# A change to a kernel

A Trainium2 kernel in raw Bass. Each change is traced through the code before it is run; then its result is given, and at the end why.

## The inputs

From the reference program:

~~~python
D_MODEL = 2048
BATCH = 1
SEQ = 256
DEPTH = 2
D_MIX = D_MODEL
EPS = 1e-6
SWA_HEAD_DIM = 64
SWA_HEADS = D_MIX // 2 // SWA_HEAD_DIM
SWA_KV_HEADS = 4
SWA_GROUP = SWA_HEADS // SWA_KV_HEADS
SWA_WIDTH = SWA_HEADS * SWA_HEAD_DIM
SWA_KV_WIDTH = SWA_KV_HEADS * SWA_HEAD_DIM
WINDOW = 128
ROT_DIM = SWA_HEAD_DIM // 4
ROPE_THETA = 500000.0
SG_WIDTH = D_MIX // 4
SG_GROUPS = 8
SG_GROUP_DIM = SG_WIDTH // SG_GROUPS
SG_CHUNK = 128
GLA_HEADS = 4
GLA_WIDTH = D_MIX // 4
GLA_DV = GLA_WIDTH // GLA_HEADS
GLA_DK = GLA_DV // 2
GLA_KEY_WIDTH = GLA_HEADS * GLA_DK
GLA_GATE_RANK = 16
GLA_GATE_TAU = 16.0
GLA_CHUNK = 64
IN_SIZES = (SWA_WIDTH, SWA_KV_WIDTH, SWA_KV_WIDTH,
            SG_WIDTH, SG_WIDTH,
            GLA_KEY_WIDTH, GLA_KEY_WIDTH, GLA_WIDTH,
            GLA_GATE_RANK,
            D_MIX)
IN_PROJ_WIDTH = SWA_WIDTH + 2 * SWA_KV_WIDTH + 2 * SG_WIDTH + 2 * GLA_KEY_WIDTH + GLA_WIDTH + GLA_GATE_RANK + D_MIX
CHUNK = 64
Q_BLOCK = 128
HA = 8
HB = 4
def setup_inputs(seed=0):
    out = dict(first_inputs(seed))
    for name, value in second_inputs(seed + 1).items():
        if name != "x":
            out[name + "_2"] = value
    return out
def setup_inputs(seed=0):
    import zlib
    import numpy as np
    out = dict(_drawn_inputs(seed))
    spreads = {}
    factors = {'swa_sinks': 7.861,
     'sg_ln_g': 6.328,
     'sg_ln_b': 8.0,
     'gla_b_gate': 3.141,
     'gla_norm_g': 2.973,
     'attn_norm_2': 3.655,
     'q_a_norm_2': 8.0,
     'kv_a_norm_2': 8.0,
     'lambda_q1_2': 7.929,
     'lambda_q2_2': 3.064,
     'lambda_k2_2': 3.648,
     'diff_subln_2': 5.616,
     'rel_bias_2': 7.268,
     'final_norm_2': 2.797}
    for name, (base, spread) in spreads.items():
        noise = np.random.default_rng([zlib.crc32(name.encode()), seed]).standard_normal(out[name].shape)
        drawn = base * np.exp(spread * noise) if base else spread * noise
        out[name] = __import__('jax').numpy.asarray(drawn.astype(out[name].dtype))
    for name, factor in factors.items():
        out[name] = (out[name] * factor).astype(out[name].dtype)
    return out
~~~

## The kernel

This version passes the check below. Parts that the changes do not touch are left out, as marked.

~~~python
from contextlib import ExitStack
import math
import numpy as np
import concourse.bass as bass
from concourse import mybir
F32 = mybir.dt.float32
F32R = mybir.dt.float32r
I32 = mybir.dt.int32
ACT = mybir.ActivationFunctionType
ALU = mybir.AluOpType
AX = mybir.AxisListType
P = 128
TOK = 2
D = 2048
KC = D // P
DEPTH = 2
# ... lines 17 to 21 left out
COLS = 512
HD = 64
QH, KVH = 16, 4
C_Q, C_K, C_V, C_SU, C_SV, C_CQ, C_CK, C_CV, C_CG, C_Z = 0, 1024, 1280, 1536, 2048, 2560, 2816, 3072, 3584, 3600
W1 = 5648
SGG, SGD = 8, 64
GH, GDK, GDV, RANK = 4, 64, 128, 16
LEVELS = 7
HALF = 8
C_CQ2, C_CKV, C_KR, C_QB, C_KB, C_VB, C_QC, C_KC, C_VC = 0, 384, 512, 576, 1088, 1600, 2112, 2624, 3136
W2 = 3648
HA, NOPE, ROPE, VA = 8, 128, 64, 128
# ... lines 34 to 85 left out
        return self.n[sem.name]
    def so_far(self, sem):
        return self.n.get(sem.name, 0)
class Job:
# ... lines 90 to 95 stand in the diff
        self.groups = [(k, min(per, chunks - k)) for k in range(0, chunks, per)]
def build(nc, io):
    ctx = ExitStack()
    with ctx:
# ... lines 100 to 119 left out
        hT_hi = sb("hT_hi", [P, KC, 2 * P], F32R)
        hT_lo = sb("hT_lo", [P, KC, 2 * P], F32R)
# ... lines 122 to 129 left out
        cols1 = sb("cols1", [P, DEPTH, 90])
        mod = sb("mod", [P, DEPTH, 3 * KC])
        cols2 = sb("cols2", [P, DEPTH, 36])
        c_col = sb("c_col", [P, KC])
        minus_half = sb("minus_half", [P, 8])
        stat = sb("stat", [P, 64])
# ... lines 136 to 145 left out
        proj = A1("proj", [P, TOK, W1])
# ... lines 147 to 150 left out
        hcol = A1("hcol", [P, KC])
        gcol = A1("gcol", [P, KC])
# ... lines 153 to 170 left out
        sgw = A1("sgw", [P, SGG, P])
        sgln = A1("sgln", [P, 2, COLS])
        gq = A1k("gq", [P, 2, 2, 2 * P])
        qlev = A1k("qlev", [P, 2, 2, 2 * P])
# ... lines 175 to 180 stand in the diff
        A2 = Area(work_at)
        proj2 = A2("proj2", [P, TOK, W2])
        qm = A2("qm", [P, TOK, HA * (NOPE + ROPE)])
# ... lines 184 to 186 left out
        probs2 = A2("probs2", [P, 2, COLS])
# ... lines 188 to 208 left out
        junk_m = A2m("junk_m", [P, COLS])
# ... lines 210 to 215 left out
        ps = ctx.enter_context(nc.psum_tensor("ps", [P, 8, COLS], F32))
        def sem(name):
            return ctx.enter_context(nc.semaphore(name))
        raw_landed = [sem(f"raw_landed{i}") for i in range(RAW_SLOTS)]
        class S:
# ... lines 221 to 228 left out
            act_evacuated = sem("act_evacuated")
            dve_evacuated = sem("dve_evacuated")
# ... lines 231 to 242 left out
            rstd_ready = sem("rstd_ready")
# ... lines 244 to 253 left out
            xn_ready = sem("xn_ready")
            y_ready = sem("y_ready")
            x_ready = sem("x_ready")
# ... lines 257 to 267 left out
        jobs = {}
# ... lines 269 to 273 left out
        mod_sums = {}
        mod_end = {}
# ... lines 276 to 279 left out
        def plan(job, mods=(), num=0, den=1):
            job.L, job.T = state["L"], state["T"]
            job.E = state[job.evac]
            n = job.tiles * len(job.groups)
            for q in range(n):
                i, (k0, cnt) = q // len(job.groups), job.groups[q % len(job.groups)]
                c0 = job.col0 + i * job.width
                loads.append((job.w[k0 * P:(k0 + cnt) * P, c0:c0 + job.width], cnt, job.width))
                group_at.append(len(loads) - 1)
                L = state["L"]
                for _ in range((q + 1) * num // den - q * num // den):
                    if mods:
                        l, t, g = mods.pop(0)
                        mods_after.setdefault(L, []).append(mod_group(l, t, g))
                        if g == MOD_GROUPS - 1:
                            mod_sums[L + 1] = (l, t)
                state["L"] += 1
            state["T"] += job.tiles
            state[job.evac] += job.tiles
            jobs[job.name] = job
            order.append(job)
        MOD_TILES = 3 * D // COLS
        MOD_GROUPS = KC // 2
        hT = (hT_hi, hT_lo)
        mods_first = [mod_group(0, t, g) for t in range(8) for g in range(MOD_GROUPS)]
        mods = [(0, t, g) for t in range(8, MOD_TILES) for g in range(MOD_GROUPS)]
        for l in range(DEPTH):
            w = io["w_in"][l]
            if l + 1 < DEPTH:
                mods += [(l + 1, t, g) for t in range(MOD_TILES) for g in range(MOD_GROUPS)][:8 * MOD_GROUPS]
# ... lines 310 to 328 stand in the diff
                plan(Job(f"up{l}{h}", io["w_up_2"][l], KC, UPC, COLS, hT, col0=h * UPC))
                plan(Job(f"down{l}{h}", io["w_down_2"][l, h * UPC:(h + 1) * UPC], UPC // P, D, COLS,
                         (uT_hi, uT_lo), evac="dve"))
        def each_group(jobs_):
            for job in jobs_:
                for i in range(job.tiles):
                    for j in range(len(job.groups)):
                        yield job, i, j, job.L + i * len(job.groups) + j
        def count(jobs_):
            return sum(job.tiles * len(job.groups) for job in jobs_) + 1
        def take(steps, k):
            for _ in range(k):
                next(steps)
        def finish(steps):
            for _ in steps:
                pass
        def share(total, slots):
            return [(s + 1) * total // slots - s * total // slots for s in range(slots)]
        def interleave(wide, total, mixer, slots):
            for k in share(total, slots):
                take(wide, k)
                next(mixer)
            finish(mixer)
        def bank(job, i, t):
            return 2 * ((job.T + i) % 2) + t
# ... lines 354 to 366 left out
        def repeat(ap, times):
            return ap.unsqueeze(1).broadcast_to([ap.shape[0], times, ap.shape[-1]])
# ... lines 369 to 403 left out
        GLA_SLOTS = 3 + LEVELS + 1 + 3
        MIX1_SLOTS = 1 + swa.slots() + 3 + GLA_SLOTS
# ... lines 406 to 411 left out
        def rstd_value(l, k):
            return 4 * DEPTH + 4 * l + k + 1
        def x_complete(eng, l, half):
            if half == 1:
                eng.wait_ge(S.dve_evacuated, jobs[f"oc{l}"].E + 4)
            elif l:
                eng.wait_ge(S.dve_evacuated, jobs[f"down{l - 1}1"].E + 4)
            else:
                eng.wait_ge(S.x_ready, 4 * DEPTH)
        @block.sync
        def _(sp):
            sp.dma_start(c_col[:], io["c"]).then_inc(S.const_landed, 16)
            sp.dma_start(cst[:], io["const"]).then_inc(S.const_landed, 16)
            sp.dma_start(cols1[:], io["cols1"]).then_inc(S.const_landed, 16)
            sp.dma_start(x[:], io["x"][0].rearrange("(t p) n -> p t n", p=P)).then_inc(S.x_landed, 16)
            for G, (src, cnt, width) in enumerate(loads):
# ... lines 428 to 430 left out
                dst = raw[:, slot, 0:cnt * width].rearrange("p (c n) -> p c n", c=cnt)
                sp.dma_start(dst, src.rearrange("(c p) n -> p c n", p=P)).then_inc(raw_landed[slot], 16)
# ... lines 433 to 437 left out
        def _(pool):
            n = Tally()
            def rsqrt(cnt, at=0):
                pool.wait_ge(S.var_ready, n(S.var_ready))
                pool.tensor_tensor(stat[:, 8 + at:8 + at + cnt], stat[:, at:at + cnt], minus_half[:, 0:cnt], ALU.pow
                                   ).then_inc(S.rstd_ready, 1)
            pool.memset(minus_half[:], -0.5).then_inc(S.pool_step, 1)
            pool.wait_ge(S.pool_step, 1)
            for dst, src in ((cols2[:], io["cols2"]), (stat[:, 32:34].bitcast(I32), io["positions"]),
# ... lines 447 to 450 left out
                pool.dma_start(dst, src).then_inc(S.small_landed, 16)
            for l in range(DEPTH):
                if l:
                    pool.wait_ge(S.x_ready, 4 * l)
# ... lines 455 to 459 left out
                for lev in range(1, LEVELS + 2):
                    pool.wait_ge(S.gla_q, n(S.gla_q))
                    pool.tensor_tensor(klev[:, lev % 2], glf[:, lev % 2], gq[:, 1], ALU.mult).then_inc(S.gla_k, 1)
# ... lines 463 to 477 left out
            pool.wait_ge(S.dve_evacuated, jobs["down11"].E + 4)
# ... lines 479 to 481 left out
        def _(act):
            n = Tally()
            def link(ins):
                ins.then_inc(S.act_step, 1)
                act.wait_ge(S.act_step, n(S.act_step))
            def hi(job, j, L):
                G = group_at[L]
                act.wait_ge(raw_landed[G % RAW_SLOTS], 16 * (G // RAW_SLOTS + 1))
                if L >= SPLIT_SLOTS:
                    act.wait_ge(S.group_multiplied, L - SPLIT_SLOTS + 1)
                w = job.groups[j][1] * job.width
                act.activation(w_hi[:, L % SPLIT_SLOTS, 0:w], raw[:, G % RAW_SLOTS, 0:w], ACT.Copy
# ... lines 494 to 502 stand in the diff
                    for t in range(TOK):
                        a = act.activation(u_nat[:, i % 2, t], ps[:, bank(job, i, t)], ACT.Relu, scale=stat[:, 8 + t:9 + t])
                        a.then_inc(S.act_evacuated if t else S.act_step, 1)
                    act.wait_ge(S.act_step, n(S.act_step))
                    act.wait_ge(S.act_evacuated, job.E + i + 1)
# ... lines 508 to 521 stand in the diff
                        link(act.activation(probs[:, t], src, ACT.Square, accum_out=stat[:, 16 + 4 * t + i:17 + 4 * t + i]))
                    elif kind == "uq":
                        dst, scale = qm[:, t, c:c + job.width], stat[:, 12 + t:13 + t]
# ... lines 525 to 530 stand in the diff
                n(S.act_step)
            def split_bank(dst, b, scale=None, bias=None):
                act.wait_ge(S.act_bank_filled, n(S.act_bank_filled))
                u = n(S.lhs_hi) - 1
                if u >= 2:
                    act.wait_ge(S.lhs_ready, u - 1)
                src = ps[:, 6 + (n.so_far(S.act_bank_filled) - 1) % 2]
                if scale is None:
                    act.activation(hf[:, u % 2].rearrange("p c n -> p (c n)"), src, ACT.Copy).then_inc(S.act_bank_drained, 1)
                    act.wait_ge(S.act_bank_drained, n.so_far(S.act_bank_filled))
                else:
                    for c in range(2):
                        k = 2 * b + c
                        kw = {"bias": bias[:, k:k + 1]} if bias is not None else {}
                        a = act.activation(hf[:, u % 2, c], src[:, c * 2 * P:(c + 1) * 2 * P],
                                           ACT.Identity if kw else ACT.Copy, scale=scale[:, k:k + 1], **kw)
# ... lines 547 to 549 left out
                act.activation(dst[:, 2 * b:2 * b + 2].rearrange("p c n -> p (c n)"),
                               hf[:, u % 2].rearrange("p c n -> p (c n)"), ACT.Copy).then_inc(S.lhs_hi, 1)
            def square_sums(i, src, junk):
                for t in range(TOK):
# ... lines 554 to 564 stand in the diff
                        if j == 0:
                            split_bank(lead[0], at, *lead[1:])
                    hi(job, j, L)
                    if lead and job is first and i == 0 and j + 1 < len(job.groups):
                        split_bank(lead[0], at + j + 1, *lead[1:])
                    last = len(job.groups) - 1
# ... lines 571 to 584 stand in the diff
                b = 6 + (n.so_far(S.act_bank_filled) - 1) % 2
                act.activation(dst, ps[0:dst.shape[0], b, 0:width], ACT.Copy, scale=scale).then_inc(S.act_bank_drained, 1)
            def attention(m):
                for i, (dst, sources, rows) in enumerate(m.prep):
                    bank_copy(dst, len(sources) * P)
# ... lines 590 to 627 left out
            def mixers1(l):
                yield
                yield from attention(swa)
                for _ in range(3):
                    yield
                yield from gla(l)
            def mla_steps(l):
                act.wait_ge(S.lam_in, l + 1)
                act.activation(stat[:, 48:50], stat[:, 48:50], ACT.Exp).then_inc(S.lam_exp, 1)
# ... lines 637 to 650 left out
            act.wait_ge(S.x_landed, 16)
            for l in range(DEPTH):
                for i in range(D // COLS):
                    if l:
# ... lines 655 to 678 stand in the diff
                    act.wait_ge(S.squares_ready, n(S.squares_ready))
                finish(steps)
                act.wait_ge(S.rstd_ready, rstd_value(l, 1))
                finish(wide([q, k], (cT_hi, cols2[:, l, 32:36])))
                steps = wide([r])
                interleave(steps, count([r]), mla_steps(l), 1 + mla.slots())
                finish(steps)
                oa, ob, oc_ = (jobs[f"{name}{l}"] for name in ("oa", "ob", "oc"))
# ... lines 687 to 695 stand in the diff
            def link(ins):
                ins.then_inc(S.dve_step, 1)
                dve.wait_ge(S.dve_step, n(S.dve_step))
            def lo(job, j, L):
                dve.wait_ge(S.hi_ready, L + 1)
                w, s = job.groups[j][1] * job.width, L % SPLIT_SLOTS
                dve.tensor_tensor(w_lo[:, s, 0:w], raw[:, group_at[L] % RAW_SLOTS, 0:w], w_hi[:, s, 0:w].bitcast(F32),
                                  ALU.subtract).then_inc(S.group_read, 1)
            def evacuate(job, i):
                dve.wait_ge(S.group_multiplied, tile_multiplied(job, i))
                if job.E + i:
                    dve.wait_ge(S.dve_evacuated, job.E + i)
# ... lines 708 to 712 left out
                a.then_inc(S.dve_evacuated, 1)
            def dve_bank():
                u = n(S.dve_bank_filled)
                dve.wait_ge(S.dve_bank_filled, u)
                return 4 + (u - 1) % 2
            def drained(ins):
                ins.then_inc(S.dve_bank_drained, 1)
                dve.wait_ge(S.dve_bank_drained, n(S.dve_bank_drained))
# ... lines 721 to 733 left out
            def mod_out(l, t):
                b = dve_bank()
                drained(dve.tensor_tensor(mod[:, l, 4 * t:4 * t + 4], ps[:, b, 0:4],
                                          cols1[:, l, 16 + 4 * t:20 + 4 * t], ALU.add))
            def wide(jobs_, lead=None):
                first, prev = jobs_[0], None
                for job, i, j, L in each_group(jobs_):
                    if lead and job is first and i == 0:
                        at = job.lhs0 // 2
                        if j == 0:
                            split_bank(*lead, at)
                    lo(job, j, L)
                    if lead and job is first and i == 0 and j + 1 < len(job.groups):
                        split_bank(*lead, at + j + 1)
                    if L in mod_sums:
                        mod_out(*mod_sums[L])
                    for m in mods_after.get(L, ()):
                        mod_product(*m)
                    last = len(job.groups) - 1
                    if j == min(1, last) and prev:
                        evacuate(*prev)
                    if job.kind == "up" and i and j == 7:
                        turned(i - 1)
                    if job.kind == "down" and i == 0 and j == 7:
                        turned(UPC // COLS - 1)
                    if j == last:
                        prev = (job, i) if job.evac == "dve" else None
                    yield
                if prev:
                    evacuate(*prev)
                yield
# ... lines 765 to 770 left out
            def turned(i):
                for half in range(2):
# ... lines 773 to 775 left out
                    dve.tensor_scalar(h_, ps[:, b], 1.0, None, ALU.mult).then_inc(S.uT_ready, 1)
                    dve.wait_ge(S.uT_ready, n(S.uT_ready))
                    drained(dve.tensor_tensor(l_, ps[:, b], h_.bitcast(F32), ALU.subtract))
# ... lines 779 to 785 left out
            def x_variance():
                dve.wait_ge(S.squares_ready, n(S.squares_ready, 2 * D // COLS))
# ... lines 788 to 791 left out
            def rstd():
                dve.wait_ge(S.rstd_ready, n.so_far(S.var_ready))
# ... lines 794 to 811 left out
            def softmax(m, l, g):
# ... lines 813 to 823 left out
                drained(a)
# ... lines 825 to 831 left out
            def out(m, g):
# ... lines 833 to 841 left out
                if m is not dif:
                    drained(dve.tensor_tensor(m.out(t, hs), o, spread(rec, m.dv), ALU.mult))
# ... lines 844 to 851 left out
                drained(a)
            def rotation1(l):
                dve.wait_ge(S.act_evacuated, jobs[f"in{l}"].E + 3)
                heads = QH + KVH
                tmp = [v.rearrange("p (h n) -> p h n", h=heads) for v in turned_tmp]
                for t in range(TOK):
                    qk = proj[:, t, 0:heads * HD].rearrange("p (h d) -> p h d", d=HD)
                    cos, sin = repeat(cs1[:, 0, t], heads), repeat(cs1[:, 1, t], heads)
                    link(rotate(lambda a, b: qk[:, :, a:b], cos, sin, HALF, tmp))
                for t in range(TOK):
                    k = proj[:, t, C_K:C_V].rearrange("p (h d) -> p h d", d=HD).unsqueeze(2).broadcast_to([P, KVH, 2, HD])
                    r = dve.tensor_copy(keys2[t].rearrange("p (h a d) -> p h a d", h=KVH, a=2), k)
                r.then_inc(S.rotated, 1)
# ... lines 865 to 871 stand in the diff
                    a = dve.tensor_scalar(stat[:, t:t + 1], stat[:, 25 + 2 * t:26 + 2 * t], EPS, None, ALU.add)
                    if t == 0:
                        link(a)
                a.then_inc(S.var_ready, 1)
                n(S.var_ready)
                for half in range(2):
                    b = dve_bank()
                    drained(dve.tensor_tensor(sgwT[:, 4 * half:4 * half + 4], ps[:, b].rearrange("p (g t) -> p g t", g=4),
                                              repeat(K["tril"], 4), ALU.mult))
# ... lines 881 to 890 left out
                for half in range(2):
# ... lines 892 to 899 left out
                    drained(a)
# ... lines 901 to 913 left out
            def consume(lev):
                for t in range(TOK if lev <= LEVELS else 1):
                    b = dve_bank()
                    if lev <= LEVELS:
                        drained(dve.copy_predicated(pairs[:, t].rearrange("p (h n) -> p h n", h=GH),
                                                    repeat(levels[:, lev], GH),
                                                    ps[:, b].rearrange("p (h n) -> p h n", h=GH)))
                    else:
                        drained(dve.tensor_copy(pairs[:, 2], ps[:, b]))
            def gla(l):
# ... lines 924 to 926 left out
                drained(dve.tensor_scalar(glx[:, 1], ps[:, b, 2 * P:4 * P], cols1[:, l, 73:74], None, ALU.add))
# ... lines 928 to 941 left out
                for lev in range(1, LEVELS + 2):
                    dve.wait_ge(S.gla_factor, n(S.gla_factor))
                    dve.tensor_tensor(qlev[:, lev % 2], glf[:, lev % 2], gq[:, 0], ALU.mult).then_inc(S.gla_q, 1)
# ... lines 945 to 951 left out
                for t in range(TOK):
                    b = dve_bank()
                    drained(dve.tensor_copy(oc[:, t * COLS:(t + 1) * COLS], ps[:, b]))
# ... lines 955 to 965 left out
            def mixers1(l):
                yield from rotation1(l)
                yield from attention(swa, l)
                yield from spatial(l)
                yield from gla(l)
            def mla_steps(l):
                dve.wait_ge(S.rows_landed, rows_value(2, l, "first"))
                link(dve.tensor_tensor(lamt[:], lam4[:, 0:2], lam4[:, 2:4], ALU.mult))
                dve.tensor_reduce(stat[:, 48:50], lamt[:], AX.X, ALU.add).then_inc(S.lam_in, 1)
                dve.wait_ge(S.act_evacuated, jobs[f"ukv{l}"].E + 4)
# ... lines 976 to 987 left out
            def dif_steps(l, lam_init):
# ... lines 989 to 998 left out
                for t in range(TOK):
                    link(dve.tensor_tensor(yd[t], yd[t], spread(stat[:, 8 + 4 * t:12 + 4 * t], P), ALU.mult))
                    dve.scalar_tensor_tensor(out=yd[t], in0=yd[t], scalar=1.0 - lam_init, in1=repeat(subln[:], 4),
                                             op0=ALU.mult, op1=ALU.mult).then_inc(S.yd_ready, 1)
                yield
            def chk_steps(l):
                for half in range(2):
                    b = dve_bank()
                    drained(dve.tensor_tensor(bias_c[:, 2 * half:2 * half + 2], ps[:, b].rearrange("p (h k) -> p h k", h=2),
# ... lines 1008 to 1037 left out
            for l in range(DEPTH):
                dve.scalar_tensor_tensor(out=hcol[:], in0=mod[:, l, KC:2 * KC], scalar=1.0, in1=cols1[:, l, 0:KC],
                                         op0=ALU.add, op1=ALU.mult).then_inc(S.hcol_ready, 1)
                x_variance()
                rstd()
                for i in range(D // COLS):
                    for t in range(TOK):
# ... lines 1045 to 1054 stand in the diff
                    y = proj[:, :, C_Z + at0:C_Z + at0 + w]
                    dve.tensor_tensor(y, y, proj[:, :, c:c + w], ALU.mult).then_inc(S.y_ready, 1)
                def diagonal(i):
                    for k in range(4):
# ... lines 1059 to 1090 stand in the diff
                finish(wide([q, k], (cT_hi, cT_lo)))
                interleave(wide([r]), count([r]), mla_steps(l), 1 + mla.slots())
                dve.wait_ge(S.lam_exp, l + 1)
                a = dve.tensor_scalar(stat[:, 52:53], stat[:, 48:49], stat[:, 49:50], lam_init, ALU.subtract, ALU.add)
                a.then_inc(S.mla_done, 1)
                dve.wait_ge(S.mla_done, l + 1)
                oa, ob, oc_ = (jobs[f"{name}{l}"] for name in ("oa", "ob", "oc"))
# ... lines 1098 to 1105 stand in the diff
            for t in range(TOK):
                dve.scalar_tensor_tensor(out=fout[:, t], in0=x[:, t], scalar=stat[:, 8 + t:9 + t], in1=frow[:],
                                         op0=ALU.mult, op1=ALU.mult).then_inc(S.final_ready, 1)
        @block.tensor
        def _(pe):
# ... lines 1111 to 1116 left out
            def dve_bank():
                u = n(S.dve_bank_filled) - 1
                if u >= 2:
                    pe.wait_ge(S.dve_bank_drained, u - 1)
                return 4 + u % 2
# ... lines 1122 to 1130 left out
            def multiply(job, i, j, L):
                hi, lo = job.lhs
                T = job.T + i
                if j == 0 and T >= 2:
                    before = next(b for b in order if b.T <= T - 2 < b.T + b.tiles)
                    pe.wait_ge(S.act_evacuated if before.evac == "act" else S.dve_evacuated,
                               before.E + T - 2 - before.T + 1)
                pe.wait_ge(S.group_read, group_at[L] + 1)
# ... lines 1139 to 1150 left out
            def mod_total(l, t, G):
                pe.wait_ge(S.group_read, G + 1)
                b = dve_bank()
                for j in range(4):
                    for a in range(2):
                        mm = pe.matmul(ps[:, b, j:j + 1], acc[:, t % 2, a, j * P:(j + 1) * P],
                                       K["ones"][:, 0:1], start=a == 0, stop=a == 1)
                mm.then_inc(S.dve_bank_filled, 1)
            def turn_u(i):
                pe.wait_ge(S.u_ready, n(S.u_ready))
                for c0 in (0, 2):
                    b = dve_bank()
                    for a in range(4):
                        c = c0 + a // 2
# ... lines 1165 to 1176 stand in the diff
                        if j == 0:
                            turn(0)
                        if j + 1 < len(job.groups):
                            turn(j + 1)
                    if L in mod_sums:
                        l, t = mod_sums[L]
                        mod_total(l, t, mod_end[l, t])
                    yield
                yield
            def products(jobs_, lead=False):
                for job, i, j, L in each_group(jobs_):
                    if lead and job is jobs_[0] and i == 0:
                        pe.wait_ge(S.lhs_ready, n(S.lhs_ready))
                    if (job.kind == "up" and i or job.kind == "down" and i == 0) and j == 4:
                        turn_u((i - 1) % (UPC // COLS))
                    if job.kind == "down" and i == 0 and j in (0, 14):
                        dve_done()
                    multiply(job, i, j, L)
                    yield
                yield
# ... lines 1197 to 1199 left out
            def together(fill, product, k):
                for _ in range(k):
                    both(fill, product, 1)
            def interleave_pe(fill, product, total, mixer, slots):
                for k in share(total, slots):
                    take(fill, k)
                    next(mixer)
                    take(product, k)
                finish(mixer)
# ... lines 1209 to 1241 left out
            def spatial(l):
# ... lines 1243 to 1252 left out
                for half in range(2):
                    b = dve_bank()
                    for j in range(4):
                        g = 4 * half + j
                        mm = pe.matmul(ps[:, b, j * P:(j + 1) * P].rearrange("p (n c) -> p n c", n=TOK), sgwT[:, g],
                                       proj[:, :, C_SV + g * SGD:C_SV + (g + 1) * SGD], start=True, stop=True)
# ... lines 1259 to 1265 stand in the diff
                act_done()
                transposes([proj[:, t, C_CK + kt * P:C_CK + (kt + 1) * P] for kt in range(2) for t in range(TOK)])
                b = dve_bank()
                for kt in range(2):
                    mm = pe.matmul(ps[:, b, kt * 2 * P:(kt + 1) * 2 * P], gup[:, l, kt * P:(kt + 1) * P], cgT[:],
# ... lines 1271 to 1308 left out
            def mixers1(l):
                yield
                pe.wait_ge(S.rotated, n(S.rotated))
                yield from attention(swa)
                yield from spatial(l)
                yield from gla(l)
# ... lines 1315 to 1322 left out
            def chk_steps(l):
                pe.wait_ge(S.rows_landed, rows_value(2, l))
                for half in range(2):
                    b = dve_bank()
                    pe.matmul(ps[:, b], K["flip"], bias_c[:, 2 * half:2 * half + 2].rearrange("p h k -> p (h k)"),
                              start=True, stop=True).then_inc(S.dve_bank_filled, 1)
                yield
                yield from attention(chk)
            pe.wait_ge(S.const_landed, 48)
            pe.wait_ge(S.small_landed, 16 * 6)
# ... lines 1333 to 1355 stand in the diff
                dve_done()
                oa, ob, oc_ = (jobs[f"{name}{l}"] for name in ("oa", "ob", "oc"))
                interleave_pe(fills([oa], lambda c, t: y_mla[:, t, c * P:(c + 1) * P]), products([oa], lead=True), count([oa]),
                              dif_steps(l), dif.slots() + 2)
                pe.wait_ge(S.yd_ready, TOK * (l + 1))
                interleave_pe(fills([ob], lambda c, t: proj2[:, t, C_QB + c * P:C_QB + (c + 1) * P]),
                              products([ob], lead=True), count([ob]), chk_steps(l), 1 + chk.slots())
# ... lines 1363 to 1369 stand in the diff
           "gla_w_gate_up", "gla_norm_g", "w_in_2", "w_uq_2", "w_ukv_2", "w_o_2", "w_up_2", "w_down_2",
           "diff_subln_2", "final_norm_2")
def columns(v):
# ... lines 1373 to 1397 left out
~~~

## The check

Each version is built for the chip and then run in the instruction-level simulator with its race detector on. The run must end, and the outputs must be finite and agree with the reference within bounds. A version can fail by a data race, a semaphore race, a deadlock, NaN or inf, wrong values, a read of memory that it has not written, or a refusal by the build. The simulator fills memory that was never written with NaN and refuses most reads of bytes that still belong to an earlier tile.

## Change 1, to the kernel above

~~~diff
--- before.py
+++ after.py
@@ -90,6 +90,7 @@
     def __init__(self, name, w, chunks, ncols, width, lhs, col0=0, lhs0=0, evac="act"):
         self.name, self.w, self.chunks, self.width, self.lhs = name, w, chunks, width, lhs
         self.kind = name.rstrip("01")
+        self.layer = int(name[len(self.kind)])
         self.tiles = ncols // width
         self.col0, self.lhs0, self.evac = col0, lhs0, evac
         per = max(1, GROUP // width) if width >= 256 else chunks
@@ -175,6 +176,7 @@
         klev = A1k("klev", [P, 2, 2, 2 * P])
         pairs = A1k("pairs", [P, 3, COLS])
         xn = proj
+        gp = [proj[:, i // 2, D + i % 2 * COLS:D + (i % 2 + 1) * COLS] for i in range(4)]
         out_sb = proj
         oc = gle[:, :, :, :].rearrange("p a b n -> p (a b n)")
         osq = glf[:, :, :, :].rearrange("p a b n -> p (a b n)")
@@ -310,19 +312,18 @@
             else:
                 mods += [(l, t, g) for t in range(8, MOD_TILES) for g in range(MOD_GROUPS)]
             plan(Job(f"in{l}", w, KC, 3 * COLS, COLS, hT), mods, 1, 1)
-            plan(Job(f"rest{l}", w, KC, 4 * COLS, COLS, hT, col0=3 * COLS), mods, 6, 8)
-            plan(Job(f"cg{l}", w, KC, RANK, RANK, hT, col0=C_CG))
+            plan(Job(f"rest{l}", w, KC, C_Z - 3 * COLS, (C_Z - 3 * COLS) // 6, hT, col0=3 * COLS), mods, 1, 2)
             plan(Job(f"z{l}", w, KC, D, COLS, hT, col0=C_Z), mods, 6, 8)
             plan(Job(f"out{l}", io["w_out"][l], KC, D, COLS, hT), mods, 1, 1)
             assert not mods
         for l in range(DEPTH):
             w = io["w_in_2"][l]
-            plan(Job(f"c2{l}", w, KC, COLS, COLS, hT))
-            plan(Job(f"kr{l}", w, KC, ROPE, ROPE, hT, col0=C_KR))
-            plan(Job(f"in2{l}", w, KC, COLS, COLS, hT, col0=C_QB))
+            tile = W2 // 8
+            plan(Job(f"c2{l}", w, KC, 2 * tile, tile, hT))
+            plan(Job(f"in2{l}", w, KC, tile, tile, hT, col0=2 * tile))
             plan(Job(f"uq{l}", io["w_uq_2"][l], 3, HA * (NOPE + ROPE), COLS, (cT_hi, cT_lo)))
             plan(Job(f"ukv{l}", io["w_ukv_2"][l], 1, HA * (NOPE + VA), COLS, (cT_hi, cT_lo), lhs0=3))
-            plan(Job(f"rest2{l}", w, KC, W2 - C_KB, COLS, hT, col0=C_KB))
+            plan(Job(f"rest2{l}", w, KC, 5 * tile, tile, hT, col0=3 * tile))
             for name, k0, cnt in (("oa", 0, 8), ("ob", 8, 4), ("oc", 12, 4)):
                 plan(Job(f"{name}{l}", io["w_o_2"][l, k0 * P:(k0 + cnt) * P], cnt, D, COLS, hT, lhs0=k0, evac="dve"))
             for h in range(2):
@@ -494,9 +495,11 @@
                                ).then_inc(S.hi_ready, 1)
             def evacuate(job, i):
                 act.wait_ge(S.group_multiplied, tile_multiplied(job, i))
-                kind = job.kind
+                kind, l = job.kind, job.layer
                 if kind == "up":
-                    l, h = int(job.name[-2]), int(job.name[-1])
+                    h = int(job.name[-1])
+                    if h == 0 and i == 0:
+                        act.wait_ge(S.rstd_ready, rstd_value(l, 3))
                     done = 2 * job.tiles * (2 * l + h)
                     if i >= 2 or done:
                         act.wait_ge(S.uT_ready, done + 2 * max(i - 1, 0))
@@ -508,14 +511,23 @@
                     u = u_nat[:, i % 2].rearrange("p t n -> p (t n)")
                     act.activation(u, u, ACT.Square).then_inc(S.u_ready, 1)
                     return
+                if kind in ("in", "rest"):
+                    c0, c1 = job.col0 + i * job.width, job.col0 + (i + 1) * job.width
+                    pieces = [(max(c0, a), min(c1, b), g) for a, b, g in ((0, C_SU, False), (C_SU, C_CQ, True), (C_CQ, C_Z, False))
+                              if max(c0, a) < min(c1, b)]
+                    pieces = [(t, *piece) for t in range(TOK) for piece in pieces]
+                    for k, (t, a, b, g) in enumerate(pieces):
+                        ins = act.activation(proj[:, t, a:b], ps[:, bank(job, i, t), a - c0:b - c0],
+                                             ACT.Gelu_apprx_tanh if g else ACT.Copy)
+                        if k < len(pieces) - 1:
+                            link(ins)
+                    ins.then_inc(S.act_evacuated, 1)
+                    return
                 for t in range(TOK):
                     src = ps[:, bank(job, i, t), 0:job.width]
                     c = job.col0 + i * job.width
                     f, scale = ACT.Copy, 1.0
-                    if kind in ("in", "rest", "cg"):
-                        dst = proj[:, t, c:c + job.width]
-                        f = ACT.Gelu_apprx_tanh if C_SU <= c < C_CQ else ACT.Copy
-                    elif kind == "z":
+                    if kind == "z":
                         dst, f = proj[:, t, c:c + job.width], ACT.Silu
                     elif kind == "out":
                         dst = out_sb[:, t, c:c + job.width]
@@ -525,6 +537,8 @@
                     elif kind == "ukv":
                         dst, scale = kv[:, t, c:c + job.width], stat[:, 14 + t:15 + t]
                     else:
+                        if kind == "c2" and i == 0:
+                            act.wait_ge(S.rstd_ready, rstd_value(l, 0))
                         dst, scale = proj2[:, t, c:c + job.width], stat[:, 8 + t:9 + t]
                     a = act.activation(dst, src, f, scale=scale)
                     a.then_inc(S.act_evacuated if t else S.act_step, 1)
@@ -554,11 +568,11 @@
                     act.activation(junk, src[:, t, i * COLS:(i + 1) * COLS], ACT.Square,
                                    accum_out=stat[:, 16 + 4 * t + i:17 + 4 * t + i]).then_inc(S.squares_ready, 1)
                     act.wait_ge(S.squares_ready, n(S.squares_ready))
+            def squares_of(job, i, junk):
+                act.wait_ge(S.dve_evacuated, job.E + i + 1)
+                square_sums(i, x, junk)
             def wide(jobs_, lead=None, junk=None):
                 first, prev = jobs_[0], None
-                def squares_of(i):
-                    act.wait_ge(S.dve_evacuated, jobs_[-1].E + i + 1)
-                    square_sums(i, x, junk)
                 for job, i, j, L in each_group(jobs_):
                     if lead and job is first and i == 0:
                         at = job.lhs0 // 2
@@ -571,14 +585,12 @@
                     if j == min(1, last) and prev:
                         evacuate(*prev)
                     if junk is not None and job is jobs_[-1] and i and j == min(3, last):
-                        squares_of(i - 1)
+                        squares_of(job, i - 1, junk)
                     if j == last:
                         prev = (job, i) if job.evac == "act" else None
                     yield
                 if prev:
                     evacuate(*prev)
-                if junk is not None:
-                    squares_of(3)
                 yield
             def bank_copy(dst, width=COLS, scale=1.0):
                 act.wait_ge(S.act_bank_filled, n(S.act_bank_filled))
@@ -655,24 +667,27 @@
                         act.wait_ge(S.x_ready, 4 * (l - 1) + i + 1)
                     square_sums(i, x, probs[:, 0])
                 act.wait_ge(S.hcol_ready, l + 1)
-                a, b, c, z, o = (jobs[f"{name}{l}"] for name in ("in", "rest", "cg", "z", "out"))
-                steps = wide([a, b, c, z], (hT_hi, hcol, mod[:, l]))
+                a, b, z, o = (jobs[f"{name}{l}"] for name in ("in", "rest", "z", "out"))
+                steps = wide([a, b, z], (hT_hi, hcol, mod[:, l]))
                 take(steps, count([a]) - 1 + 2)
-                interleave(steps, count([b, c, z]) - 2, mixers1(l), MIX1_SLOTS)
+                interleave(steps, count([b, z]) - 2, mixers1(l), MIX1_SLOTS)
                 finish(steps)
                 finish(wide([o], (hT_hi,)))
             for l in range(DEPTH):
-                x_complete(act, l, 0)
                 if l == 0:
                     act.wait_ge(S.small_landed, 16 * 6)
+                a, b, q, k, r = (jobs[f"{name}{l}"] for name in ("c2", "in2", "uq", "ukv", "rest2"))
+                steps = wide([a, b], (hT_hi, cols2[:, l, 0:KC]))
+                take(steps, 2)
+                if l == 0:
                     for i in range(D // COLS):
+                        act.wait_ge(S.x_ready, 4 * (DEPTH - 1) + i + 1)
                         square_sums(i, x, probs2[:, 0])
-                act.wait_ge(S.rstd_ready, rstd_value(l, 0))
-                a, b, c, q, k, r = (jobs[f"{name}{l}"] for name in ("c2", "kr", "in2", "uq", "ukv", "rest2"))
-                steps = wide([a, b, c], (hT_hi, cols2[:, l, 0:KC]))
-                take(steps, count([a, b]) - 1 + 2)
+                else:
+                    squares_of(jobs[f"down{l - 1}1"], 3, probs2[:, 0])
+                take(steps, count([a]) - 1)
                 act.wait_ge(S.act_step, n.so_far(S.act_step))
-                act.wait_ge(S.act_evacuated, b.E + 1)
+                act.wait_ge(S.act_evacuated, a.E + 2)
                 for j, (t, c0, c1) in enumerate(((0, C_CQ2, C_CKV), (1, C_CQ2, C_CKV), (0, C_CKV, C_KR), (1, C_CKV, C_KR))):
                     act.activation(kv[:, 0, 0:c1 - c0], proj2[:, t, c0:c1], ACT.Square, accum_out=stat[:, 4 + j:5 + j]
                                    ).then_inc(S.squares_ready, 1)
@@ -687,9 +702,12 @@
                 interleave(wide([oa], (hT_hi,)), count([oa]), dif_steps(), dif.slots() + 2)
                 interleave(wide([ob], (hT_hi,)), count([ob]), chk_steps(), 1 + chk.slots())
                 finish(wide([oc_], (hT_hi,), junk=probs2[:, 0]))
-                act.wait_ge(S.rstd_ready, rstd_value(l, 3))
-                finish(wide([jobs[f"{name}{l}{h}"] for h in range(2) for name in ("up", "down")],
-                            (hT_hi, cols2[:, l, KC:2 * KC]), junk=junk_m[:]))
+                steps = wide([jobs[f"{name}{l}{h}"] for h in range(2) for name in ("up", "down")],
+                             (hT_hi, cols2[:, l, KC:2 * KC]), junk=junk_m[:])
+                take(steps, 2)
+                squares_of(oc_, 3, probs2[:, 0])
+                finish(steps)
+            squares_of(jobs["down11"], 3, junk_m[:])
         @block.vector
         def _(dve):
             n = Tally()
@@ -865,7 +883,7 @@
                 yield
             def spatial(l):
                 v = proj[:, :, C_SV:C_SV + COLS]
-                dve.wait_ge(S.act_evacuated, jobs[f"rest{l}"].E + 2)
+                dve.wait_ge(S.act_evacuated, jobs[f"rest{l}"].E + 3)
                 for t in range(TOK):
                     link(dve.bn_stats(bn[:, t], v[:, t]))
                     link(dve.bn_aggr(stat[:, 24 + 2 * t:26 + 2 * t], bn[:, t]))
@@ -1045,10 +1063,10 @@
                         k = slice(i * COLS, (i + 1) * COLS)
                         a = dve.tensor_scalar(xn[:, t, k], x[:, t, k], stat[:, 8 + t:9 + t], None, ALU.mult)
                     a.then_inc(S.xn_ready, 1)
-                a, b, c, z, o = (jobs[f"{name}{l}"] for name in ("in", "rest", "cg", "z", "out"))
-                steps = wide([a, b, c, z], (hT_hi, hT_lo))
+                a, b, z, o = (jobs[f"{name}{l}"] for name in ("in", "rest", "z", "out"))
+                steps = wide([a, b, z], (hT_hi, hT_lo))
                 take(steps, count([a]) - 1 + 2)
-                interleave(steps, count([b, c, z]) - 2, mixers1(l), MIX1_SLOTS)
+                interleave(steps, count([b, z]) - 2, mixers1(l), MIX1_SLOTS)
                 finish(steps)
                 dve.wait_ge(S.act_evacuated, jobs[f"z{l}"].E + 4)
                 for at0, c, w in ((0, C_Q, 1024), (1024, C_SU, COLS), (1536, C_CV, COLS)):
@@ -1059,32 +1077,45 @@
                         a = dve.tensor_scalar(diag[i % 2][:, k * P:(k + 1) * P], ident, gcol[:, 4 * i + k:4 * i + k + 1],
                                               None, ALU.mult)
                     a.then_inc(S.diag_ready, 1)
+                dve.wait_ge(S.y_ready, 3 * (l + 1))
+                link(dve.tensor_tensor(gcol[:], mod[:, l, 2 * KC:3 * KC], cols1[:, l, 74:90], ALU.mult))
                 steps = wide([o], (hT_hi, hT_lo))
-                take(steps, 16)
-                link(dve.tensor_tensor(gcol[:], mod[:, l, 2 * KC:3 * KC], cols1[:, l, 74:90], ALU.mult))
+                take(steps, 8)
                 diagonal(0)
-                diagonal(1)
+                for i in range(D // COLS):
+                    take(steps, 1)
+                    if i + 1 < D // COLS:
+                        diagonal(i + 1)
+                    b = dve_bank()
+                    drained(dve.tensor_copy(gp[i], ps[:, b]))
+                def times_gp(i):
+                    dve.wait_ge(S.act_evacuated, o.E + i + 1)
+                    v = out_sb[:, :, i * COLS:(i + 1) * COLS]
+                    return dve.tensor_tensor(v, v, repeat(gp[i], TOK), ALU.mult)
+                for i in range(3):
+                    take(steps, 8 if i else 0)
+                    if i:
+                        times_gp(i - 1)
+                take(steps, 3)
+                times_gp(2)
                 finish(steps)
-                dve.wait_ge(S.act_evacuated, o.E + 4)
+                link(times_gp(3))
                 sum_tiles()
                 rstd()
                 for i in range(D // COLS):
-                    b = dve_bank()
                     k = slice(i * COLS, (i + 1) * COLS)
                     for t in range(TOK):
-                        a = dve.scalar_tensor_tensor(out=out_sb[:, t, k], in0=out_sb[:, t, k], scalar=stat[:, 8 + t:9 + t],
-                                                     in1=ps[:, b], op0=ALU.mult, op1=ALU.mult)
-                    drained(a)
-                    dve.tensor_tensor(x[:, :, k], x[:, :, k], out_sb[:, :, k], ALU.add).then_inc(S.x_ready, 1)
-                    if i + 2 < D // COLS:
-                        diagonal(i + 2)
+                        a = dve.scalar_tensor_tensor(out=x[:, t, k], in0=out_sb[:, t, k], scalar=stat[:, 8 + t:9 + t],
+                                                     in1=x[:, t, k], op0=ALU.mult, op1=ALU.add)
+                    a.then_inc(S.x_ready, 1)
                 dve.wait_ge(S.x_ready, 4 * (l + 1))
             for l in range(DEPTH):
                 lam_init = 0.8 - 0.6 * math.exp(-0.3 * l)
+                a, b, q, k, r = (jobs[f"{name}{l}"] for name in ("c2", "in2", "uq", "ukv", "rest2"))
+                steps = wide([a, b], (hT_hi, hT_lo))
+                take(steps, 2)
                 x_variance()
-                a, b, c, q, k, r = (jobs[f"{name}{l}"] for name in ("c2", "kr", "in2", "uq", "ukv", "rest2"))
-                steps = wide([a, b, c], (hT_hi, hT_lo))
-                take(steps, count([a, b]) - 1 + 2)
+                take(steps, count([a]) - 1)
                 dve.wait_ge(S.squares_ready, n(S.squares_ready, 4))
                 variance([(4, 6, C_CKV), (6, 8, C_KR - C_CKV)])
                 finish(steps)
@@ -1098,8 +1129,10 @@
                 interleave(wide([oa], (hT_hi, hT_lo)), count([oa]), dif_steps(l, lam_init), dif.slots() + 2)
                 interleave(wide([ob], (hT_hi, hT_lo)), count([ob]), chk_steps(l), 1 + chk.slots())
                 finish(wide([oc_], (hT_hi, hT_lo)))
+                steps = wide([jobs[f"{name}{l}{h}"] for h in range(2) for name in ("up", "down")], (hT_hi, hT_lo))
+                take(steps, 2)
                 x_variance()
-                finish(wide([jobs[f"{name}{l}{h}"] for h in range(2) for name in ("up", "down")], (hT_hi, hT_lo)))
+                finish(steps)
             x_variance()
             rstd()
             dve.wait_ge(S.rows_landed, 16 * (ROWS1 * DEPTH + ROWS2 * DEPTH + 1))
@@ -1165,12 +1198,17 @@
                         mm = pe.transpose(ps[:, b, a * P:(a + 1) * P], u_nat[:, i % 2, a % 2, c * P:(c + 1) * P], ident)
                     mm.then_inc(S.dve_bank_filled, 1)
             def fills(jobs_, lead=None):
+                kind, l = jobs_[0].kind, jobs_[0].layer
                 def turn(b):
-                    if b == 0 or jobs_[0].kind == "out":
-                        if jobs_[0].kind == "out":
-                            pe.wait_ge(S.y_ready, 3 * int(jobs_[0].name[-1]) + (1, 1, 1, 1, 2, 2, 3, 3)[b])
-                    if jobs_[0].kind == "in":
-                        pe.wait_ge(S.xn_ready, 4 * int(jobs_[0].name[-1]) + b // 2 + 1)
+                    if kind == "out":
+                        pe.wait_ge(S.y_ready, 3 * l + (1, 1, 1, 1, 2, 2, 3, 3)[b])
+                    elif kind == "in":
+                        pe.wait_ge(S.xn_ready, 4 * l + b // 2 + 1)
+                    elif kind == "c2" and l == 0:
+                        pe.wait_ge(S.x_ready, 4 * (DEPTH - 1) + b // 2 + 1)
+                    elif kind in ("c2", "up"):
+                        last = jobs[f"down{l - 1}1" if kind == "c2" else f"oc{l}"]
+                        pe.wait_ge(S.dve_evacuated, last.E + b // 2 + 1)
                     transposes([lead(c, t) for c in (2 * b, 2 * b + 1) for t in range(TOK)])
                 for job, i, j, L in each_group(jobs_):
                     if lead and job is jobs_[0] and i == 0:
@@ -1259,7 +1297,7 @@
                     mm.then_inc(S.dve_bank_filled, 1)
                 yield
             def gla(l):
-                pe.wait_ge(S.act_evacuated, jobs[f"cg{l}"].E + 1)
+                pe.wait_ge(S.act_evacuated, jobs[f"rest{l}"].E + 6)
                 transposes([proj[:, t, C_CG:C_CG + RANK] for t in range(TOK)], RANK)
                 transposes([proj[:, t, C_CQ + kt * P:C_CQ + (kt + 1) * P] for kt in range(2) for t in range(TOK)])
                 yield
@@ -1333,23 +1371,25 @@
             for t in range(8):
                 mod_total(0, t, mod_end[0, t])
             for l in range(DEPTH):
-                a, b, c, z, o = (jobs[f"{name}{l}"] for name in ("in", "rest", "cg", "z", "out"))
-                fill = fills([a, b, c, z], lambda c, t: xn[:, t, c * P:(c + 1) * P])
-                product = products([a, b, c, z], lead=True)
+                a, b, z, o = (jobs[f"{name}{l}"] for name in ("in", "rest", "z", "out"))
+                fill = fills([a, b, z], lambda c, t: xn[:, t, c * P:(c + 1) * P])
+                product = products([a, b, z], lead=True)
                 together(fill, product, count([a]) - 1 + 2)
-                interleave_pe(fill, product, count([b, c, z]) - 2, mixers1(l), MIX1_SLOTS)
+                interleave_pe(fill, product, count([b, z]) - 2, mixers1(l), MIX1_SLOTS)
                 finish(product)
                 fill, product = fills([o], lambda c, t: proj[:, t, C_Z + c * P:C_Z + (c + 1) * P]), products([o], lead=True)
-                together(fill, product, count([o]))
+                together(fill, product, 8)
                 for i in range(D // COLS):
+                    take(fill, 1)
                     pe.wait_ge(S.diag_ready, n(S.diag_ready))
                     b = dve_bank()
                     pe.matmul(ps[:, b], K["ones"], diag[i % 2], start=True, stop=True).then_inc(S.dve_bank_filled, 1)
+                    take(product, 1)
+                together(fill, product, count([o]) - 12)
             for l in range(DEPTH):
-                x_complete(pe, l, 0)
-                a, b, c, q, k, r = (jobs[f"{name}{l}"] for name in ("c2", "kr", "in2", "uq", "ukv", "rest2"))
+                a, b, q, k, r = (jobs[f"{name}{l}"] for name in ("c2", "in2", "uq", "ukv", "rest2"))
                 x_chunk = lambda c, t: x[:, t, c * P:(c + 1) * P]
-                together(fills([a, b, c], x_chunk), products([a, b, c], lead=True), count([a, b, c]))
+                together(fills([a, b], x_chunk), products([a, b], lead=True), count([a, b]))
                 together(fills([q, k], lambda c, t: proj2[:, t, c * P:(c + 1) * P]), products([q, k], lead=True), count([q, k]))
                 interleave_pe(fills([r]), products([r]), count([r]), mla_steps(), 1 + mla.slots())
                 pe.wait_ge(S.act_evacuated, r.E + r.tiles)
@@ -1363,7 +1403,6 @@
                 dve_done()
                 together(fills([oc_], lambda c, t: proj2[:, t, C_QC + c * P:C_QC + (c + 1) * P]),
                          products([oc_], lead=True), count([oc_]))
-                x_complete(pe, l, 1)
                 mlp = [jobs[f"{name}{l}{h}"] for h in range(2) for name in ("up", "down")]
                 together(fills(mlp, x_chunk), products(mlp, lead=True), count(mlp))
 _INPUTS = ("x", "w_mod", "w_in", "w_out", "swa_sinks", "sg_w", "sg_ln_g", "sg_ln_b",
~~~

### Trace

1. Hunks in order.
- `Job.layer`: a digit parsed from the name.
- `gp`: four views of `proj` columns 2048..3072, no new memory.
- Plan: `rest` is 6 tiles of 344 and absorbs `cg`. `c2` is 2 tiles of 456, `in2` 1, `rest2` 5; `kr` is gone. Mods in `rest` go from 6/8 to 1/2.
- ACT evacuation: pieces for `in`/`rest`; rstd waits move to the first `up` and `c2` tiles.
- ACT squares: `squares_of` is hoisted, and tile 3 is handled after two steps of the next pass.
- DVE: `spatial` waits `rest.E + 3`; the gate goes through `gp`; x is updated in one instruction; `x_variance` moves.
- PE: per-bank waits in `turn`, `gla` waits `rest.E + 6`, diag products move to steps 8..11, and `x_complete` calls go.

2. Names and widths. `rstrip("01")` gives "c2" from "c20", "in2" from "in21", "up" from "up01"; `name[len(kind)]` is then the layer. (3600-1536)/6 = 344 and 3648/8 = 456 are exact. `GROUP` is left out, but 512-wide tiles pair with `MOD_GROUPS = KC // 2` and `j == 7`, so it is about 1024, giving two chunks per group for 344 and 456 too. Both widths fit a 512-column bank. Closed.

3. Mods. Layer 0 holds 32 + 64 = 96. `in` takes 24, `rest` 48/2 = 24 (formerly 32*6/8 = 24), `z` 24, `out` the last 24. `assert not mods` holds. Mod tiles 8..11 of a layer finish 8 groups into `rest`'s share, before the earlier `gcol` read.

4. ACT pieces. `in` tiles give one Copy piece per token. `rest` tile 2 spans 2224..2568 and splits at 2560 into Gelu and Copy. Tile 5 ends at 3600 = `C_Z`. PSUM slices `a - c0:b - c0` stay within 344. Each non-final piece is `link`ed, which tallies `act_step`; the last alone increments `act_evacuated`, once per tile. The early `return` skips the ending `n(S.act_step)`, correctly. `rest.E + 3` covers columns to 2568, past the end of SV at 2560. `rest.E + 6` covers CG.

5. Can the PE wait for `rest.E + 6` lock up? `interleave_pe` issues fill, mixer, then product. Let S be `swa.slots()`. The first `gla` slot is S+4 of S+18, with 79 takes in total after the initial two. Rest's last product is take 46, so (S+4)*79//(S+18) >= 46 is needed: S=16 gives 20*79//34 = 46. ACT evacuates tile 5 at `z` j=1, take 48: 21*79//34 = 48 by that slot. So S of 16 or more is enough. `slots()` is left out. Sixteen heads over two token tiles, at four heads per 512-column bank for the first tile and two for the second, make 12 groups before any preparation slots. That, with the preparation slots, supports enough slots, without proving it. The margin is thin.

6. `gp` overlap. `out_sb` uses columns 0..2047; y reads 0..1023, 1536..2047, 3072..3583 and z from 3600. `gp` uses 2048..3071, that is SV, CQ and CK. Their readers are DVE's own spatial steps, the spatial products and the gla transposes, which PE issues before the gla products; DVE drained the results of the spatial and gla products before finishing the mixer. Next layer's `rest` evacuation writes there only after ACT waits `hcol_ready`, which DVE raises after its last `times_gp`. ACT and DVE queues are strict FIFO per the Trainium skill's PSUM page. Closed.

7. Diag sequence. DVE takes steps 0..7, writes diag 0, then per i: one step, diagonal(i+1), bank i, drain. PE: 8 together, then per i: fill step, wait diag, product into a bank, multiply. Is diag reused early? diagonal(2) writes `diag[0]` after `dve_bank()` of i=0 has seen that product finish. diagonal(3) likewise follows i=1. Is bank order equal with mod sums? Layer 0 has sums at out steps 0, 8, 16, 24. At step 8 PE does `mod_total` inside `take(fill, 1)` and then diag; DVE does `mod_out` inside its take and then the diag bank. Equal. The total is 8+4+21 = 33 = `count([o])`. The storage of `diag` is left out, so nothing about its aliasing can be added.

8. `times_gp`. Tile 0 is waited for after DVE step 19, tile 1 after 27, tile 2 after 30; ACT evacuates them at steps 9, 17, 25. Tile 3 comes after `finish`. No cycle. RAW on `gp` is closed by `drained`. The operand `repeat(gp[i], TOK)` is [P,2,512], matching v. Do squares now include the gate? ACT squares `src`, the PSUM bank, so rstd is unaffected. Product gp * out * rstd + x equals the old value. `link(times_gp(3))` precedes `scalar_tensor_tensor`.

9. Layer start without `x_complete`. PE `turn(b)` covers x columns 256b..256b+255, and `b // 2 + 1` names their 512-column tile: b=0 needs 1, b=4 needs 3, b=7 needs 4. For `c2` of layer 1 it names `down01`, the last addition. For `up`, `oc{l}`. DVE performs those final evacuations in `finish` before the new steps, so no cycle. hT is overwritten only after PE transposes, which follow all earlier products; PE matmuls complete in program order according to the Trainium skill's TensorE page.

10. Early ACT work against DVE's reads of `out_sb`. By its `x_ready` waits alone, ACT could square tile 0 into `probs2` while DVE still updates x tile 1. `proj2` plus `qm` is 29184 + 12288 = 41472 bytes before `probs2`, whereas `out_sb` ends 30784 bytes into `proj`. The offset of `proj` in A1 is partly left out; no collision is visible. `proj2` writes start with `c2` tile 0 at step 9, behind `rstd_value(l, 0)`, which follows squares, `x_variance` and hence every x update. Closed.

11. Squares cycle. ACT takes 2 steps, then squares; DVE takes 2 steps, then waits for 8 squares. ACT's first two steps need only DVE splits that DVE issues within its two. ACT's evacuation wait comes at step 9, after its squares. For mlp, `squares_of(oc_, 3)` waits for a DVE evacuation made before the new steps, and `up` tile 0 waits for rstd at step 9. The last call after the loop supplies `down11`, tile 3. Counts remain 8.

12. Does PE read cols 456..511 before `c2` tile 1 lands? `fills([q, k])` turn(1) transposes 256..511 with no direct wait. The bank-reuse wait in `in2` covers only `c2` tile 0. But ACT takes 18 steps, evacuates tile 1 at step 17 and waits `act_evacuated, a.E + 2` before issuing `hi` for step 18. DVE `lo` waits for that `hi_ready`, and PE `multiply` for its `group_read`, before any q transposes. Ordered. `in2` and `rest2` together supply the rest, and the PE wait `r.E + r.tiles` still stands.

13. No certain fault was found. The riskiest new access is the PE transpose of proj2 columns 456..511, closed by `act.wait_ge(S.act_evacuated, a.E + 2)` ahead of the later `hi`. The residual danger is a hang in step 5 if `swa.slots()` were below 16, and then aliasing in unprinted allocations. The forecast is a pass.

Verdict before the run: it passes the check (chance of passing: 80 in 100).

### Result

The version deadlocked.

~~~text
DeadlockException: Deadlock detected!
simulate(): machine quiescent with 7 timeline(s) still parked — deadlock:
  Core 0: DVE waits for ACT, ACT waits for PE, PE waits for DVE.
  Core 0: DVE is stuck at I-8679 (TensorTensor, kernel.py:787): lhs_hi (Sem124) is 10 and must be >= 11. ACT I-3230 (Activation, kernel.py:564) would add 1, but comes 2 instructions after I-3227, where ACT is stuck; 73 more instructions would add to it.
  Core 0: ACT is stuck at I-3227 (EventSemaphore, just before kernel.py:553): act_bank_filled (Sem116) is 31 and must be >= 32. PE I-14364 (Matmult, kernel.py:1162) would add 1, but comes 4 instructions after I-14360, where PE is stuck; 174 more instructions would add to it.
  Core 0: PE is stuck at I-14360 (EventSemaphore, just before kernel.py:1162): y_ready (Sem140) is 3 and must be >= 4. DVE I-9643 (TensorTensor, kernel.py:1074) would add 1, but comes 581 instructions after I-8679, where DVE is stuck; 2 more instructions would add to it.
  Core 0: SP is stuck at I-620 (DMACopy, kernel.py:433): group_read (Sem112) is 243 and must be >= 244. DVE I-8683 (TensorScalarPtr, kernel.py:750) would add 1, but comes 3 instructions after I-8679, where DVE is stuck; 944 more instructions would add to it.
  Core 0: PL is stuck at I-2538 (TensorTensor, kernel.py:443): var_ready (Sem127) is 3 and must be >= 4. DVE I-8890 (TensorScalarPtr, kernel.py:799) would add 1, but comes 138 instructions after I-8679, where DVE is stuck; 13 more instructions would add to it.
~~~

## Trying a fix

PE waits for `y_ready` 4 and has 3; ACT waits for bank 32 from PE, and DVE for `lhs_hi` 11 from ACT. The 10 splits are 8 for `in0` and 2 for `out0`, so PE is at `turn(2)` of `out0`, where `3 * l + 1` should be 1. The change made `turn` read `l` of `fills`, but `l, t = mod_sums[L]` in that function rebinds it. The 24 + 24 + 24 products of `in0`, `rest0` and `z0` end a group of 8, so step 0 of `out0` totals a tile of layer 1 after turns 0 and 1. Turn 2 then sees `l` = 1 and waits for layer 1's y. A repair can leave `fills`'s own `l` alone; passing the tuple without unpacking it into names does that. DVE's `mod_out(*mod_sums[L])` already does so.

~~~diff
--- before.py
+++ after.py
@@ -1218,6 +1218,5 @@
                             turn(j + 1)
                     if L in mod_sums:
-                        l, t = mod_sums[L]
-                        mod_total(l, t, mod_end[l, t])
+                        mod_total(*mod_sums[L], mod_end[mod_sums[L]])
                     yield
                 yield
~~~

`l` in `fills` now stays `jobs_[0].layer`, so all turns of `out0` wait for counts 1 to 3, which have been reached. The key of `mod_end` is the same `(l, t)` pair, so the totals are unchanged and no count or space moves. The remaining risk lies in what the hang hid: the diag products at steps 8 to 11, `gp`, and the early squares of the second half. Their printed orders hold; aliasing in left-out allocations is likely harmless. Chance of passing: 83 in 100.

The patched version passed the check.

The run confirms the cause, and that the diag products, `gp` and the early squares, which the hang hid, raise no error in the check; the patched version was not run on a chip. The patch cures the fault: it no longer rebinds the `l` of `fills`, adds no wait and gives up no part of the change. The forecast's word on aliasing was, as it said, a guess at left-out lines. Renaming the two names in `fills` would serve as well.

## Why change 1 failed

The deciding rule is Python's closure binding, visible in the code: a nested function reads the enclosing local when it is called, so `turn` sees the latest `l` of `fills`. The earlier kernel rebound `l` there too, but its `turn` parsed `jobs_[0].name` instead. The wrong threshold is emitted into the program, so a chip would hang too (not run); the Trainium skill's page on debugging hangs lists unsatisfiable semaphore waits as a cause.

The trace in hindsight. Step 9 took `turn` as correct by checking `b // 2 + 1` and the job names of the `c2` and `up` branches alone. It never evaluated `pe.wait_ge(S.y_ready, 3 * l + (1, 1, 1, 1, 2, 2, 3, 3)[b])`, and assumed that `l` keeps `jobs_[0].layer`. The assignment from `mod_sums[L]`, printed in the kernel a few lines below the end of that hunk and left unchanged, shows otherwise.

Step 7 found a mod sum at `out` step 0 but did not set down its value, (1, 4). Step 3 had the counts that give it: layer 0's list of 96 begins with only 32 groups of its own layer.

Step 1 called the new item merely "per-bank waits", missing that the source of the layer index also changed.

Steps 5 and 13 placed the residual hang risk on `swa.slots()`. The failing run had already raised `y_ready` to 3, after layer 0's mixer, so that wait was met there, and the patched version met it in layer 1 too.

To carry over. When a change hoists a value into a local that a nested function reads, search the whole enclosing function for later assignments to that name. Then evaluate what the nested function computes from that name, its waits included, at the calls that follow each such assignment, with the real values.
